# A change to a kernel

A Trainium2 kernel in raw Bass. Each change is traced through the code before it is run; then its result is given, and at the end why.

## The inputs

From the reference program:

~~~python
D_MODEL = 1024
BATCH = 1
SEQ = 256
DEPTH = 2
M_HEADS = 4
M_HEAD_DIM = 256
M_WIDTH = M_HEADS * M_HEAD_DIM
M_CHUNK = 128
CONV_WIDTH = 5
ATT_SLOTS = 8
ATT_HEAD_DIM = 64
ATT_PATTERNS = ((128, 1), (512, 4), (2048, 16))
N_PATTERNS = 3
ATT_HEADS = ATT_SLOTS * N_PATTERNS
ATT_WIDTH = ATT_HEADS * ATT_HEAD_DIM
ATT_OUT = ATT_SLOTS * ATT_HEAD_DIM
D_FF = -(-8 * D_MODEL // (3 * 256)) * 256
DN_ALPHA = (2 * DEPTH) ** 0.25
DN_BETA = (8 * DEPTH) ** -0.25
LN_EPS = 1e-5
NEG = -1e30
IN_SECTIONS = (2 * M_WIDTH, M_WIDTH, M_WIDTH, 4 * M_HEADS, 3 * ATT_WIDTH, 2 * D_MODEL)
N_IN = sum(IN_SECTIONS)
CTX_LEN = 256
GRID_W = 64
N_MIXERS = 4
MLP_HIDDEN = 4 * D_MODEL
N_MOD = 6
NORM_EPS = 1e-6
NEG_INF = -1e30
ATTN_HEADS = 16
ATTN_KV_HEADS = 4
ATTN_GROUP = ATTN_HEADS // ATTN_KV_HEADS
HEAD_DIM = D_MODEL // ATTN_HEADS
WINDOW = 128
ATTN_BLOCK = 128
ROPE_BASE = 10000.0
ROPE_AXIS_DIM = HEAD_DIM // 2
ROPE_FREQS = ROPE_AXIS_DIM // 2
GLA_HEADS = 4
GLA_VAL_DIM = D_MODEL
def setup_inputs(seed=0):
    out = dict(first_inputs(seed))
    for name, value in second_inputs(seed + 1).items():
        if name != "x":
            out[name + "_2"] = value
    return out
def setup_inputs(seed=0):
    import zlib
    import numpy as np
    out = dict(_drawn_inputs(seed))
    spreads = {}
    factors = {'conv_w': 5.326,
     'conv_b': 58.199,
     'gn_w': 8.0,
     'b_ada': 5.21,
     'g_pre_mix_2': 4.575,
     'g_post_mix_2': 6.206,
     'g_pre_mlp_2': 6.005,
     'g_post_mlp_2': 6.824,
     'attn_sink_2': 8.0,
     'gla_gate_bias_2': 3.632,
     'gla_g_norm_2': 40.021}
    for name, (base, spread) in spreads.items():
        noise = np.random.default_rng([zlib.crc32(name.encode()), seed]).standard_normal(out[name].shape)
        drawn = base * np.exp(spread * noise) if base else spread * noise
        out[name] = jnp.asarray(drawn.astype(out[name].dtype))
    for name, factor in factors.items():
        out[name] = (out[name] * factor).astype(out[name].dtype)
    return out
~~~

## The kernel

This version passes the check below. Parts that the changes do not touch are left out, as marked.

~~~python
import concourse.bass as bass
import concourse.mybir as mybir
import numpy as np
from contextlib import ExitStack
F32 = mybir.dt.float32
ALU = mybir.AluOpType
ACT = mybir.ActivationFunctionType
AX = mybir.AxisListType
P = 128
D = 1024
KD = D // P
T = 256
NT = T // P
DEPTH = 2
# ... lines 15 to 19 left out
M_HEADS, M_DIM = 4, 256
# ... lines 21 to 24 left out
A_WIDTH = NPAT * SLOTS * A_DIM
# ... lines 26 to 30 left out
COL_GATE = COL_O + M_WIDTH
COL_A = COL_GATE + 4 * M_HEADS
COL_GB = COL_A + 3 * A_WIDTH
RES = 2
SLOPES = np.exp2(-8.0 * np.arange(1, NPAT * SLOTS + 1, dtype=np.float32) / (NPAT * SLOTS)).astype(np.float32).reshape(NPAT, SLOTS)
RING = 7
# ... lines 37 to 39 left out
KH = KD // 2
# ... lines 41 to 82 left out
def half_panels():
    return [(l, w, k0 + h, half_of(k), c0, cols) for l, w, k0, k, c0, cols in PANELS for h in range(0, k, half_of(k))]
# ... lines 85 to 133 left out
    at, out = 0, {}
# ... lines 135 to 140 left out
M, ARENA = memory([("RING", RING * KH * PW), ("ADAW", ADA_SLOTS * 2 * CK), ("CROW", 3 * CK),
                   ("SMALL", SMALL2), ("CST", max(NCST, 2 * P + 3 * KH * T)),
                   ("ADAC", 6 * KD), ("ADACX", 6 * KD), ("COLS", 3 * KD), ("GROW", 2 * D),
                   ("H", NT * D), ("PAR", NPAR),
                   ("STAT", 32), ("GATE", 288), ("UT", KD * T), ("QK", 16 * T), ("SIG", KD * T), ("AQ", 12 * T),
                   ("AK", 12 * T), ("VM", NT * M_WIDTH), ("VA", NT * A_WIDTH), ("WORK", 12 * T)])
# ... lines 147 to 151 left out
STAGES = [*(f"layer {l}" for l in range(DEPTH)), "attn", "gla"]
def minis(n):
    return [(h, s) for h in range(M_HEADS) for s, lag in ((3, 5), (2, 4), (1, 3), (0, 1)) if n == 2 * h + lag]
# ... lines 155 to 158 left out
class Progress:
# ... lines 160 to 167 left out
    def drained(self, key):
        if key is None:
            return self.step()
        self.marks[Progress.phase, "drainer", key] = self.engine
        return self.step(key + " drained")
    def at(self, name):
        return self.marks.get((Progress.phase, self.engine, name), 1)
# ... lines 175 to 180 left out
    def of(self, phase, name):
        return self.marks.get((phase, self.engine, name), 1)
def program(nc, a, out, marks):
    with ExitStack() as ctx:
        def sem(name):
            return ctx.enter_context(nc.semaphore(name))
        arena = ctx.enter_context(nc.sbuf_tensor("arena", [P, ARENA], F32))
        banks = [ctx.enter_context(nc.psum_tensor(f"bank{i}", [P, 512], F32)) for i in range(8)]
        pe_of, act_of, dve_of = ({s: sem(f"{e}_done {s}") for s in STAGES} for e in ("pe", "act", "dve"))
        rows1_in, rows2_in = sem("rows1_in"), sem("rows2_in")
        panel_in = [sem(f"panel{i}_in") for i in range(RING)]
        panels_free = sem("panels_free")
        ada_in = [sem(f"ada{i}_in") for i in range(ADA_SLOTS)]
        start_in = [sem(f"start{ft}_in") for ft in range(KD)]
        ada_free = sem("ada_free")
        cst_in, out_done = sem("cst_in"), sem("out_done")
# ... lines 197 to 202 stand in the diff
        small_in, par2_in = sem("small_in"), sem("par2_in")
        row_out, row_in = sem("row_out"), sem("row_in")
        decay_out, decay_in = sem("decay_out"), sem("decay_in")
        gate_rows = nc.dram_tensor("gate_rows", (len(GATE_ROWS), D), F32).ap()
        decay_rows = nc.dram_tensor("decay_rows", (DEPTH, 4 * PW), F32).ap()
        PE, AC, DV = (Progress(n, marks) for n in ("pe", "act", "dve"))
        def area(start, *shape):
            n = int(np.prod(shape))
            v = arena[:, start:start + n]
            if len(shape) == 1:
                return v
            names = "abcd"[:len(shape)]
            return v.rearrange(f"p ({' '.join(names)}) -> p {' '.join(names)}", **dict(zip(names, shape)))
        ring = area(M["RING"], RING, KH, PW)
# ... lines 217 to 227 left out
        grow = area(M["GROW"], 2, D)
# ... lines 229 to 239 left out
        UT = area(M["UT"], KD, T)
        QK = area(M["QK"], 16, T)
        SIG = area(M["SIG"], KD, T)
        AQ = area(M["AQ"], 12, T)
        AK = area(M["AK"], 12, T)
# ... lines 245 to 247 left out
        VA = area(M["VA"], NT, A_WIDTH)
# ... lines 249 to 253 left out
        def by_residue(x):
            return x.rearrange("p (m r) -> p r m", r=RES)
        def in_classes(x):
            return x.rearrange("p (r m) -> p r m", r=RES)
# ... lines 258 to 319 left out
        g1 = G0 + 11264
# ... lines 321 to 329 left out
        gv_sums = {i: area(at, KH, T) for i, at in ((5, G0 + 1024), (6, G0 + 8192), (7, g1 + 2816), (4, g1 + 3840))}
# ... lines 331 to 338 left out
        def start_panel(q):
# ... lines 340 to 342 left out
            return area(M["QK"] + (n - 1) * 2 * CK if n < 6 else M["VA"] + (n - 6) * 2 * CK, 2, CK)
        def slot(n, k, cols):
            if cols == WIDE:
                return ring[:, n % RING, :, :].rearrange("p a b -> p (a b)").unsqueeze(1)
            return ring[:, n % RING, :k, :cols]
        def half_source(job, q):
            return a["w_ada"][job, q * HP:q * HP + HP, :].rearrange("(c p) k -> p c k", p=P)
        def settled(engine, stage):
            engine.wait_ge(pe_of[stage], PE.of(stage, "end"))
            engine.wait_ge(act_of[stage], AC.of(stage, "end"))
            engine.wait_ge(dve_of[stage], DV.of(stage, "end"))
        def combos(stage, nh):
            return [area(M["CST"] + 2 * P + KH * nh * i, KH, nh) for i in range(3)]
# ... lines 356 to 361 stand in the diff
        down_k = [half_of(min(KD, FFT - KD * kg)) for kg in range(3)]
        down_sum = area(M["SIG"], KH, 2 * P)
        down_at = {5: M["SIG"] + 1024, 6: M["SIG"] + 1536, 4: M["VA"] + 2048, 7: M["VA"] + 2560}
        down_out = area(M2["UT2"], KD, 2 * T)
        up_x = [UT[:, KH * j:KH * j + KH, P * n:P * n + P] for j in range(2) for n in range(2)]
        up_sums = {i: area(M["QK"] + KH * P * j, KH, P) for j, i in enumerate((5, 6, 7, 4))}
        UP = [(name, p) for p in range(5) for name in ("W1", "W3")]
        spare_sum = area(M["SIG"] + 1024, KH, 2 * P)
# ... lines 370 to 404 left out
        def tile(key):
            return banks[marks.get((Progress.phase, "bank", key), 0)]
        block = ctx.enter_context(nc.Block())
        @block.tensor
        def _(pe):
            st = {"next": 0, "tenant": {}, "held": set(), "panel": 0, "free": 0}
            def open_tile(key, b=None):
                if b is None:
                    b = st["next"]
                    while b in st["held"]:
                        b = (b + 1) % 8
                    st["next"] = (b + 1) % 8
                if b in st["tenant"]:
                    drained(*st["tenant"][b])
                st["tenant"][b] = key, Progress.phase
                marks[Progress.phase, "bank", key] = b
                return banks[b]
            def mm(out, lhsT, rhs, start=True, stop=True, done=None, t=False):
                if t:
                    ins = nc.tensor.transpose(out, lhsT, rhs)
                else:
                    ins = nc.tensor.matmul(out, lhsT, rhs, start=start, stop=stop)
                if done:
                    ins.then_inc(pe_done, PE.step(done + " full"))
                elif st["free"]:
                    ins.then_inc(panels_free, st["free"])
                    st["free"] = 0
            def panel(k=KD):
                w = []
                for h in range(0, k, half_of(k)):
                    n = st["panel"]
                    st["panel"] += 1
                    pe.wait_ge(panel_in[n % RING], 16 * (n // RING + 1))
                    w += [ring[:, n % RING, i, :] for i in range(half_of(k))]
                return w
            def wide():
                n = st["panel"]
                st["panel"] += 1
                pe.wait_ge(panel_in[n % RING], 16 * (n // RING + 1))
# ... lines 444 to 446 left out
            def drained(key, stage=None):
                stage = stage or Progress.phase
                who = marks.get((stage, "drainer", key))
                if who == "act":
                    pe.wait_ge(act_of[stage], AC.of(stage, key + " drained"))
                if who == "dve":
                    pe.wait_ge(dve_of[stage], DV.of(stage, key + " drained"))
            def feature_tiles(key, w, n, x, k=KD, cols=0):
                ps = open_tile(key)
                for j in range(2):
                    for i in range(k):
                        mm(ps[:, j * T:j * T + T], w[i][:, cols + (2 * n + j) * P:cols + (2 * n + j + 1) * P], x[:, i, :],
                           start=(i == 0), stop=(i == k - 1), done=key if j == 1 and i == k - 1 else None)
# ... lines 460 to 490 left out
            def pe_mini(h, s):
                if s == 0:
                    pe.wait_ge(act_done, AC.at("silu 7"))
                    ps = open_tile(f"S {h}")
                    for tt in range(NT):
                        for i in range(2):
                            mm(ps[:, tt * T:tt * T + T], QK[:, 2 * h + i, tt * P:tt * P + P], QK[:, 8 + 2 * h + i, :],
                               start=(i == 0), stop=(i == 1), done=f"S {h}" if tt and i else None)
                elif s == 1:
                    pe.wait_ge(dve_done, DV.at(f"P {h}"))
                    ps = open_tile(f"PTT {h}")
                    for j in range(4):
                        mm(ps[:, j * P:j * P + P], Pm[:, j % 2, (j // 2) * P:(j // 2) * P + P], ident, t=True,
                           done=f"PTT {h}" if j == 3 else None)
                elif s == 2:
                    pe.wait_ge(act_done, AC.at(f"PTT {h} drained"))
                    if h == 0:
                        for n in range(4):
                            pe.wait_ge(act_done, AC.at(f"VM {n} drained"))
                    ps = open_tile(f"HV {h}")
                    for tt in range(NT):
                        for i in range(NT):
                            mm(ps[:, tt * T:tt * T + T], PTm[:, i, tt * P:tt * P + P], VM[:, i, h * M_DIM:(h + 1) * M_DIM],
                               start=(i == 0), stop=(i == 1), done=f"HV {h}" if tt and i else None)
                else:
                    pe.wait_ge(dve_done, DV.at(f"hn {h}"))
                    ps = open_tile(f"HT {h}")
                    for j in range(4):
                        mm(ps[:, j * P:j * P + P], hn[:, j % 2, (j // 2) * P:(j // 2) * P + P], ident, t=True,
                           done=f"HT {h}" if j == 3 else None)
            pe.sem_inc(panels_free, RING)
            pe.wait_ge(cst_in, 16)
            for l in range(DEPTH):
                PE.start(f"layer {l}")
                stage = f"layer {l}"
                pe_done, act_done, dve_done = pe_of[stage], act_of[stage], dve_of[stage]
                if l:
                    pe.wait_ge(dve_of[f"layer {l - 1}"], DV.of(f"layer {l - 1}", "ln2 0"))
                    tile_transposes("T", 0)
# ... lines 530 to 541 left out
                else:
# ... lines 543 to 548 left out
                    pe.wait_ge(dve_of[f"layer {l - 1}"], DV.of(f"layer {l - 1}", "ln2 1"))
                    tile_transposes("T", 1)
                for k in range(KD):
# ... lines 552 to 562 left out
                    for n in range(4):
                        if k == 0:
                            tiles[o_keys[n]] = open_tile(o_keys[n])
                        for j in range(2):
                            c = M_WIDTH + (2 * n + j) * P
                            mm(tiles[o_keys[n]][:, j * T:j * T + T], wides[k][:, c:c + P], UT[:, k, :],
# ... lines 569 to 577 left out
                for tt in range(NT):
                    for i in range(KD):
                        mm(ps[:, tt * 16:tt * 16 + 16], UT[:, i, tt * P:tt * P + P], w_gate[:, i, :],
                           start=(i == 0), stop=(i == KD - 1), done="G" if tt == 1 and i == KD - 1 else None)
                for p in range(4):
                    w = panel()
                    for n in range(2):
                        feature_tiles(f"QK {2 * p + n}", w, n, UT)
                        if p == 0 and n == 1:
# ... lines 587 to 590 left out
                            for j, terms in enumerate(jobs):
                                for i, (m, tt) in enumerate(terms):
                                    lastt = i == len(terms) - 1
# ... lines 594 to 606 stand in the diff
                    for i in range(KD):
                        x = UT[:, i, tt * P:tt * P + P]
                        if g:
                            x = by_residue(UT[:, i, :])[:, tt, :]
                        mm(ps[:, :PW], x, w[i][:, :PW], start=(i == 0), stop=(i == KD - 1),
# ... lines 612 to 619 stand in the diff
                        for g, (c0, c1, k0) in enumerate(((0, T, 0), (T, T + P, tt * P), (T + P, T + 2 * P, tt * P))):
                            for e in range(2):
                                rows = slice(A_DIM * e, A_DIM * e + A_DIM)
                                mm(tiles[e][:, c0:c1], AQ[rows, 4 * g + u, tt * P:tt * P + P],
                                   AK[rows, 4 * g + u, k0:k0 + c1 - c0], done=keys[e] if g == 2 else None)
# ... lines 625 to 634 left out
                def values(u):
                    if u == 0:
                        for j in range(6):
                            pe.wait_ge(act_done, AC.at(f"VA {j} drained"))
# ... lines 639 to 1053 left out
            def gv(p, i):
                a11, a12, a21, a22 = quarters(gv_panel(p))
# ... lines 1056 to 1190 left out
        def _(act):
            def func(out, x, f, **kw):
                return nc.scalar.activation(out, x, f, **kw)
            def drain(key, out, f=ACT.Copy):
                return nc.scalar.activation(out, tile(key)[:, :out.free_size()], f)
# ... lines 1196 to 1203 left out
            def row_to_dram(stage, key, cols, made_in=None):
                act.wait_ge(dve_of[made_in or stage], DV.of(made_in or stage, "next " + key if made_in else key))
                act.dma_start(gate_rows[GATE_ROWS.index((stage, key))].rearrange("(k p) -> p k", p=P), cols,
                              allow_slow_non_contiguous=True).then_inc(row_out, 16)
            def row_to_all(stage, key, x, last=None):
                act.wait_ge(row_out, rows_by(stage, last or key))
                act.dma_start(grow[:, x, :], gate_rows[GATE_ROWS.index((stage, key))].partition_broadcast(P)).then_inc(row_in, 16)
# ... lines 1211 to 1238 left out
            def act_mini(h, s):
                if s == 0:
                    act.wait_ge(dve_done, DV.at(f"negmax {h}"))
                    for j in range(4):
                        func(Am[:, j // 2, j % 2, :], Am[:, j // 2, j % 2, :], ACT.Exp, bias=small[:, 1, j:j + 1]).then_inc(
                            act_done, AC.step())
                    func(small[:, 3, :], small[:, 2, :], ACT.Exp, scale=-1.0).then_inc(act_done, AC.step(f"exp {h}"))
                elif s == 1:
                    if h:
                        act.wait_ge(pe_done, PE.at(f"HV {h - 1} full"))
                    act.wait_ge(pe_done, PE.at(f"PTT {h} full"))
                    drain(f"PTT {h}", PTm[:, :, :].rearrange("p a b -> p (a b)")).then_inc(
                        act_done, AC.drained(f"PTT {h}"))
                elif s == 2:
                    root(f"head {h}")
# ... lines 1254 to 1259 left out
            for l in range(DEPTH):
                AC.start(f"layer {l}")
                stage = f"layer {l}"
                pe_done, act_done, dve_done = pe_of[stage], act_of[stage], dve_of[stage]
                if l == 0:
# ... lines 1265 to 1267 left out
                    for i in range(1, 4):
                        act.wait_ge(pe_done, PE.at(f"T {i} full"))
                        drain(f"T {i}", UT[:, 2 * i:2 * i + 2, :].rearrange("p a b -> p (a b)")).then_inc(
# ... lines 1271 to 1275 left out
                else:
                    act.wait_ge(dve_of[f"layer {l - 1}"], DV.of(f"layer {l - 1}", "cols T"))
                    tile_modulated("T", 0, (0, 1))
                    act.wait_ge(dve_of[f"layer {l - 1}"], DV.of(f"layer {l - 1}", "ln2 1"))
                    tile_modulated("T", 1, (0,))
                for nj in range(8):
                    if nj < 4:
                        act.wait_ge(pe_done, PE.at(f"O {nj} full"))
                        drain(f"O {nj}", SIG[:, 2 * nj:2 * nj + 2, :].rearrange("p a b -> p (a b)"), ACT.Sigmoid).then_inc(
                            act_done, AC.drained(f"O {nj}"))
                    else:
# ... lines 1287 to 1290 left out
                        drain(f"VM {n}", VM[:, n % 2, PW * (n // 2):PW * (n // 2) + PW]).then_inc(
# ... lines 1292 to 1300 left out
                row_to_dram(stage, "g1", adac[:, 2, :])
                for n in range(8):
                    act.wait_ge(dve_done, DV.at(f"conv {n}"))
                    func(QK[:, 2 * n:2 * n + 2, :].rearrange("p a b -> p (a b)"),
                        cbuf[:, 2 * (n % 2):2 * (n % 2) + 2, :].rearrange("p a b -> p (a b)"), ACT.Silu).then_inc(
                        act_done, AC.step(f"silu {n}"))
                    if n == 2:
                        act.wait_ge(dve_done, DV.at("decays"))
# ... lines 1309 to 1332 stand in the diff
                        act_done, AC.drained(f"VA {n}"))
                def exponentials_of(u):
                    for n in (2 * u, 2 * u + 1):
# ... lines 1336 to 1340 left out
                def turned(u):
                    for n in (2 * u, 2 * u + 1):
                        if u:
                            act.wait_ge(pe_done, PE.at(f"AV {u - 1} full"))
                        for b in range(2):
                            act.wait_ge(pe_done, PE.at(f"PT {n} {b} full"))
                            drain(f"PT {n} {b}", PT[n % 2][:, 2 * b:2 * b + 2, :].rearrange("p a b -> p (a b)")).then_inc(
                                act_done, AC.drained(f"PT {n} {b}"))
                def values(u):
                    act.wait_ge(pe_done, PE.at(f"AV {u} full"))
                    ps = tile(f"AV {u}")
                    func(by_residue(OAT[:, u, :]), in_classes(ps[:, :T]), ACT.Copy).then_inc(
                        act_done, AC.drained(f"AV {u}"))
                def opened(b, n):
                    name = ("GA", "GB")[b]
                    act.wait_ge(pe_done, PE.at(f"{name} {n} full"))
# ... lines 1357 to 1362 stand in the diff
                turned(0)
                exponentials_of(1)
                va(3)
# ... lines 1366 to 1390 left out
                def first_up(name, p):
# ... lines 1392 to 1394 left out
                    func(up_blocks(name, p)[1, 2], tile(f"{name} {p} 1")[:, :2 * P].rearrange("p (a b) -> p a b", a=2),
                        ACT.Copy).then_inc(act_done, AC.drained(f"{name} {p} 1"))
# ... lines 1397 to 1421 left out
                drain("W1 10", sg[:, 2, :], ACT.Silu).then_inc(act_done, AC.drained("W1 10"))
                def first_product(p):
                    act.wait_ge(pe_done, PE.at(f"W2 {p} {2 - p} 2 full"))
                    func(down_block(p, 1, 2), tile(f"W2 {p} A")[:, :2 * P].rearrange("p (a b) -> p a b", a=2),
                        ACT.Copy).then_inc(act_done, AC.step(f"W2 {p} copied"))
                if l == DEPTH - 1:
                    act.wait_ge(dve_done, DV.at("W3 10 drained"))
                    act.wait_ge(params_in, 16 + 32 * DEPTH)
# ... lines 1430 to 1759 left out
        def _(dve):
# ... lines 1761 to 1879 left out
            def panel_sums(name, n, i, after, wsum=wsum):
                a11, a12, a21, a22 = quarters(n)
                made = POOL_PANELS.get((Progress.phase, name))
                if made is not None and i == 5:
                    return
                if made is not None and i == 6:
                    dve.wait_ge(mlp_sums_made, 2 * made + 2)
                if i == 5:
                    for m in (n, n + 1):
                        dve.wait_ge(panel_in[m % RING], 16 * (m // RING + 1))
                    if after:
                        dve.wait_ge(pe_done, PE.at(f"{after} full"))
                    tt_(wsum, a21, a22, ALU.add).then_inc(dve_done, DV.step(f"{name} w5"))
                    dve.wait_ge(dve_done, DV.count)
                    tt_(a21, a11, a21, ALU.subtract).then_inc(dve_done, DV.step(f"{name} w7"))
                elif i == 6:
                    dve.wait_ge(pe_done, PE.at(f"{after} full"))
                    tt_(a11, wsum, a11, ALU.subtract).then_inc(dve_done, DV.step(f"{name} w6"))
                else:
                    dve.wait_ge(pe_done, PE.at(f"{after} full"))
                    dve.wait_ge(dve_done, DV.count)
                    tt_(a12, a12, a11, ALU.subtract).then_inc(dve_done, DV.step(f"{name} w3"))
            def token_sums(name, x, tcomb, again, T7=None):
                (b11, b12, b21, b22), (T1, T2, T4) = x, tcomb
                dve.wait_ge(dve_done, DV.count)
                if again:
                    tt_(T2, b12, b11, ALU.add).then_inc(dve_done, DV.step(f"{name} x6"))
                    marks[Progress.phase, "dve", f"{name} x7"] = DV.count
                    dve.wait_ge(dve_done, DV.count)
                    tt_(T1, b22, T2, ALU.subtract).then_inc(dve_done, DV.step(f"{name} x5"))
                else:
                    tt_(T1, b12, b11, ALU.subtract).then_inc(dve_done, DV.step(f"{name} x5"))
                    dve.wait_ge(dve_done, DV.count)
                    tt_(T2, b22, T1, ALU.subtract).then_inc(dve_done, DV.step(f"{name} x6"))
                    tt_(b12 if T7 is None else T7, b22, b12, ALU.subtract).then_inc(dve_done, DV.step(f"{name} x7"))
                dve.wait_ge(dve_done, DV.count)
                tt_(T4, T2, b21, ALU.subtract).then_inc(dve_done, DV.step(f"{name} x4"))
            def first_sum(name, c, read):
                dve.wait_ge(act_done, AC.at(f"{name} 1 drained"))
                dve.wait_ge(pe_done, PE.at(f"{name} 2 full"))
                tt_(c[1, 1], c[1, 2], read(2), ALU.add).then_inc(dve_done, DV.drained(f"{name} 2"))
                marks[Progress.phase, "dve", f"{name} c11"] = DV.count
            def product_sums(name, c, read):
                dve.wait_ge(pe_done, PE.at(f"{name} 6 full"))
                dve.wait_ge(dve_done, DV.count)
                tt_(c[1, 2], c[1, 2], read(6), ALU.add).then_inc(dve_done, DV.drained(f"{name} 6"))
                dve.wait_ge(dve_done, DV.count)
                dve.wait_ge(pe_done, PE.at(f"{name} 7 full"))
                tt_(c[2, 2], c[1, 2], read(7), ALU.add).then_inc(dve_done, DV.drained(f"{name} 7"))
                dve.wait_ge(dve_done, DV.count)
                dve.wait_ge(pe_done, PE.at(f"{name} 4 full"))
                tt_(c[2, 1], c[2, 2], read(4), ALU.subtract).then_inc(dve_done, DV.drained(f"{name} 4"))
                marks[Progress.phase, "dve", f"{name} c21"] = DV.count
                yield
                dve.wait_ge(pe_done, PE.at(f"{name} 5 full"))
                tt_(c[1, 2], c[1, 2], read(5), ALU.add).then_inc(dve_done, DV.step())
                tt_(c[2, 2], c[2, 2], read(5), ALU.add).then_inc(dve_done, DV.drained(f"{name} 5"))
                marks[Progress.phase, "dve", f"{name} c22"] = DV.count
                yield
                dve.wait_ge(pe_done, PE.at(f"{name} 3 full"))
                dve.wait_ge(dve_done, DV.count)
                tt_(c[1, 2], c[1, 2], read(3), ALU.add).then_inc(dve_done, DV.drained(f"{name} 3"))
                marks[Progress.phase, "dve", f"{name} c12"] = DV.count
# ... lines 1943 to 1973 left out
            def down_sums(p, kg, i):
                n = first_of[l, "w2"] + 2 * (3 * p + kg)
                name = f"W2 {p} {kg}"
                a11, a12, a21, a22 = quarters(n, down_k[kg])
                s1 = down_sum[:, :down_k[kg]]
                if i == 5:
                    for m in (n, n + 1):
                        dve.wait_ge(panel_in[m % RING], 16 * (m // RING + 1))
                    if (p, kg) != (0, 0):
                        dve.wait_ge(pe_done, PE.at(f"W2 {p} {kg - 1} 5 full" if kg else f"W2 0 2 5 full"))
                    tt_(s1, a21, a22, ALU.add).then_inc(dve_done, DV.step(f"{name} w5"))
                    dve.wait_ge(dve_done, DV.count)
                    tt_(a21, a11, a21, ALU.subtract).then_inc(dve_done, DV.step(f"{name} w7"))
                elif i == 6:
                    dve.wait_ge(pe_done, PE.at(f"{name} 1 full"))
                    tt_(a11, s1, a11, ALU.subtract).then_inc(dve_done, DV.step(f"{name} w6"))
                else:
                    dve.wait_ge(pe_done, PE.at(f"{name} 2 full"))
                    dve.wait_ge(dve_done, DV.count)
                    tt_(a12, a12, a11, ALU.subtract).then_inc(dve_done, DV.step(f"{name} w3"))
            def down_token_sums(p, kg):
# ... lines 1995 to 1997 left out
                if p:
# ... lines 1999 to 2001 left out
                    tt_(sums[5], b22, sums[6], ALU.subtract).then_inc(dve_done, DV.step(f"{name} x5"))
                else:
                    tt_(sums[5], b12, b11, ALU.subtract).then_inc(dve_done, DV.step(f"{name} x5"))
                    dve.wait_ge(dve_done, DV.count)
                    tt_(sums[6], b22, sums[5], ALU.subtract).then_inc(dve_done, DV.step(f"{name} x6"))
                    tt_(sums[7], b22, b12, ALU.subtract).then_inc(dve_done, DV.step(f"{name} x7"))
                dve.wait_ge(dve_done, DV.count)
                tt_(sums[4], sums[6], b21, ALU.subtract).then_inc(dve_done, DV.step(f"{name} x4"))
# ... lines 2010 to 2018 left out
            def down_products(p):
# ... lines 2020 to 2027 left out
                tt_(c[1, 1], c[1, 2], read(2), ALU.add).then_inc(dve_done, DV.drained(f"W2 {p} A"))
# ... lines 2029 to 2032 left out
                tt_(c[2, 1], c[2, 2], read(4), ALU.subtract).then_inc(dve_done, DV.step())
# ... lines 2034 to 2037 left out
            def down_gained(p, tt):
                z = down_out[:, 4 * p:4 * p + 4, tt * P:tt * P + P]
                x = H[:, tt, PW * p:PW * p + PW].rearrange("p (a b) -> p a b", a=4)
                g = grow[:, 1, PW * p:PW * p + PW].rearrange("p (a b) -> p a b", a=4)
                dve.wait_ge(dve_done, DV.count)
                tt_(z, z, g, ALU.mult).then_inc(dve_done, DV.step())
# ... lines 2044 to 2051 stand in the diff
                    dve.wait_ge(dve_done, DV.count)
                    V.reduce_max(small[:, 0, :].rearrange("p (d t) -> p d t", d=2), Am[:, :, :, :], AX.X).then_inc(
                        dve_done, DV.step())
                    dve.wait_ge(dve_done, DV.count)
                    tt_(small[:, 2, :].rearrange("p (d t) -> p d t", d=2), small[:, 0, :].rearrange("p (d t) -> p d t", d=2),
# ... lines 2057 to 2062 stand in the diff
                    for j in range(4):
                        stt(Am[:, j // 2, j % 2, :], ps[:, (j % 2) * T:(j % 2) * T + T], M_DIM ** -0.5,
                            Am[:, j // 2, j % 2, :], ALU.mult, ALU.mult, accum_out=small[:, 4, j:j + 1]).then_inc(
                            dve_done, DV.drained(f"S {h}" if j == 3 else None))
# ... lines 2067 to 2139 left out
            def normalise_affine(name, tt):
# ... lines 2141 to 2145 left out
                if tt == 0:
                    dve.wait_ge(prev_in, 16 * DEPTH)
                stt(H[:, tt, :], H[:, tt, :], mv[:, tt, 0:1], rows[:, 0, :], ALU.subtract, ALU.mult).then_inc(
# ... lines 2149 to 2162 left out
            for l in range(DEPTH):
                DV.start(f"layer {l}")
                stage = f"layer {l}"
                pe_done, act_done, dve_done = pe_of[stage], act_of[stage], dve_of[stage]
                turns = list(ADA_LATER)
                if l == 0:
# ... lines 2169 to 2175 left out
                    for ft in range(KD):
# ... lines 2177 to 2185 left out
                        if ft >= 2:
                            dve.wait_ge(act_done, AC.at(f"T {ft // 2} drained"))
                            dve.wait_ge(dve_done, DV.count)
                            ts(UT[:, ft, :], UT[:, ft, :], colA[:, ft:ft + 1], colB[:, ft:ft + 1], ALU.mult,
                               ALU.add).then_inc(dve_done, DV.step(f"mod {ft}"))
                else:
                    tile_modulated("T", 1, (1,))
                    dve.wait_ge(prev_in, l * 16)
                    affine("T")
                for q in turns[:ADA_EARLY[l]]:
                    ada_turn(q, [("ada", 0)])
# ... lines 2197 to 2202 stand in the diff
                    tt_(gz[:, tt, :], ps[:, tt * 16:tt * 16 + 16], bg_row, ALU.add).then_inc(
                        dve_done, DV.drained("G" if tt else None))
                dve.wait_ge(dve_done, DV.count)
# ... lines 2206 to 2208 left out
                stt(gw[:, 3, :], z, 0.0, gw[:, 2, :], ALU.min, ALU.subtract).then_inc(dve_done, DV.step("lf"))
                for n in range(8):
                    dve.wait_ge(pe_done, PE.at(f"QK {n} full"))
                    ps = tile(f"QK {n}")
                    if n >= 2:
                        dve.wait_ge(act_done, AC.at(f"silu {n - 2}"))
# ... lines 2215 to 2229 left out
                    if n == 1:
                        dve.wait_ge(pe_done, PE.at("CS full"))
                        ps = tile("CS")
                        for d in range(2):
                            cs = ps[:, d * 32:d * 32 + 32].rearrange("p (t g) -> p t g", t=NT)[:, :, 8 * d + 4:8 * d + 8]
                            tt_(aB[:, 0, d, :, :], gz[:, :, 8 * d:8 * d + 4], cs, ALU.subtract).then_inc(dve_done, DV.step())
# ... lines 2236 to 2239 left out
                if l == 0:
                    for i in (1, 2):
                        dve.wait_ge(act_done, AC.at(f"sigmoid {i}"))
# ... lines 2243 to 2252 stand in the diff
                        if u:
                            dve.wait_ge(pe_done, PE.at(f"PT {n - 2} 1 full"))
                        x = SC[n % 2]
# ... lines 2256 to 2272 left out
                beside = iter([(q, [("ada", 0)]) for q in ADA_TAIL] +
                              [(q, [("next", 0)] if l + 1 < DEPTH else [("next", 1), ("nextx", 2)]) for q in ADA_NEXT])
                def beside_mix(n):
                    for _ in range(n):
# ... lines 2277 to 2301 left out
                dve.wait_ge(row_in, rows_by(stage, "g1"))
# ... lines 2303 to 2373 left out
            def post(tag, at, tiles_, rows_used, rows_sem, n, after=None, evict=None, z=None, by_tile=False):
                gp, _, tmp, _ = norm_places(at)
# ... lines 2376 to 2421 left out
            def fast_mlp(tag, l, nh, between, post):
# ... lines 2423 to 2442 left out
                for at, (p, kg) in enumerate(steps):
# ... lines 2444 to 2459 left out
                    if (p, kg) == (1, 2 if nh == T else 3):
                        tiles_, rows_used, sem_, count, _ = post
# ... lines 2462 to 2476 left out
                tiles_, rows_used, _, _, after = post
# ... lines 2478 to 2737 left out
            dve.wait_ge(row_in, rows_by("gla", "g1"))
# ... lines 2739 to 2751 left out
        def _(sp):
# ... lines 2753 to 2756 left out
            for n, (l, w, k0, k, c0, cols) in enumerate(half_panels()):
# ... lines 2758 to 2763 left out
                sp.dma_start(slot(n, k, cols), src).then_inc(panel_in[n % RING], 16)
                if n == RING - 1:
                    sp.dma_start(cst[:, 4 * P:], a["consts"][:, 4 * P:]).then_inc(masks_in, 16)
                    sp.dma_start(area(M["SMALL"], SMALL2), a["small"]).then_inc(small_in, 16)
            for tt in range(NT):
                sp.wait_ge(dve_of["gla"], DV.of("gla", f"mlp out x {tt}"))
# ... lines 2770 to 2772 left out
        def _(pool):
# ... lines 2774 to 2776 left out
            jobs = [(l if q in ADA_LATER else l + 1, q) for l in range(DEPTH + 1) for q in ADA_LATER + ADA_NEXT]
            def weight_sums(l, at):
                n = first_of[l, "w1"] + 2 * at
                a11, a12, a21, a22 = quarters(n)
                for m in (n, n + 1):
                    pool.wait_ge(panel_in[m % RING], 16 * (m // RING + 1))
                if sum_before(at) is not None:
                    name, p = UP[sum_before(at)]
                    pool.wait_ge(pe_of[f"layer {l}"], PE.of(f"layer {l}", f"{name} {p} 5 full"))
                    pool.wait_ge(dve_of[f"layer {l}"], DV.of(f"layer {l}", f"{name} {p} w6"))
                else:
                    pool.wait_ge(dve_of[f"layer {l}"], DV.of(f"layer {l}", "y_m"))
                    pool.wait_ge(pe_of[f"layer {l}"], PE.of(f"layer {l}", "WA 3 full"))
# ... lines 2790 to 2795 stand in the diff
                    n = first_of[1, "w_mlp_in"] + 4 + 2 * at
                    a11, a12, a21, a22 = quarters(n)
                    for m in (n, n + 1):
                        pool.wait_ge(panel_in[m % RING], 16 * (m // RING + 1))
                    fifth = "mlp out 0 5" if before == "mlp out 0 3" else f"{before} 5"
                    pool.wait_ge(pe_of["gla"], PE.of("gla", f"{fifth} full"))
                    pool.wait_ge(dve_of["gla"], DV.of("gla", f"{before} w6"))
                    nc.gpsimd.tensor_tensor(wsum, a21, a22, ALU.add).then_inc(mlp_sums_made, 1)
                    pool.wait_ge(mlp_sums_made, 2 * at + 1)
                    nc.gpsimd.tensor_tensor(a21, a11, a21, ALU.subtract).then_inc(mlp_sums_made, 1)
            def value_sums(p):
                a11, a12, a21, a22 = quarters(gv_panel(p))
                for m in range(gv_panel(p), gv_panel(p) + 2):
                    pool.wait_ge(panel_in[m % RING], 16 * (m // RING + 1))
                if p:
                    pool.wait_ge(pe_of["gla"], PE.of("gla", "GV 0 5 full"))
                    pool.wait_ge(dve_of["gla"], DV.of("gla", "GV 0 w6"))
                else:
                    pool.wait_ge(pe_of["attn"], PE.of("attn", "end"))
                    pool.wait_ge(dve_of["attn"], DV.of("attn", "end"))
                nc.gpsimd.tensor_tensor(wsum, a21, a22, ALU.add).then_inc(gv_sums_made, 1)
# ... lines 2817 to 2822 stand in the diff
                    for at in range(len(UP)):
                        weight_sums(0, at)
                if 48 <= n < 54:
# ... lines 2826 to 2830 left out
def host_layout(inputs):
# ... lines 2832 to 2835 left out
    w_in = f["w_in"]
    one, zero = np.ones(D, np.float32), np.zeros(D, np.float32)
    params, prev = [], [(one, zero)]
    for l in range(DEPTH):
        prev.append((f["ln2_g"][l], f["ln2_b"][l]))
    for l in range(DEPTH):
        params.append(np.concatenate([
# ... lines 2843 to 2845 left out
            np.moveaxis(w_in[l][:, COL_GATE:COL_A].reshape(KD, P, 16), 0, 1).reshape(P, -1),
# ... lines 2847 to 2887 left out
    for _ in range(2):
# ... lines 2889 to 2894 left out
~~~

## The check

Each version is built for the chip and then run in the instruction-level simulator with its race detector on. The run must end, and the outputs must be finite and agree with the reference within bounds. A version can fail by a data race, a semaphore race, a deadlock, NaN or inf, wrong values, a read of memory that it has not written, or a refusal by the build. The simulator fills memory that was never written with NaN and refuses most reads of bytes that still belong to an earlier tile.

## Change 1, to the kernel above

~~~diff
--- before.py
+++ after.py
@@ -197,6 +197,7 @@
         x_in = [sem(f"x{tt}_in") for tt in range(NT)]
         c_in = [sem(f"c{i}_in") for i in range(2)]
         up_sums_made, gv_sums_made = sem("up_sums_made"), sem("gv_sums_made")
+        aqk_sums_made = sem("aqk_sums_made")
         mlp_sums_made = sem("mlp_sums_made")
         masks_in, first_free = sem("masks_in"), sem("first_free")
         params_in, prev_in, ranks_in = sem("params_in"), sem("prev_in"), sem("ranks_in")
@@ -356,6 +357,23 @@
         wsum = area(M["CROW"], KH, 2 * P)
         first_of = {(l, w): min(n for n, j in enumerate(half_panels()) if j[:2] == (l, w))
                     for l in range(2) for w in ("w_mlp_in", "w_mlp_out", "w1", "w2", "w_gla") if l == 0 or w != "w_gla"}
+        aqk_first = {l: min(n for n, j in enumerate(half_panels()) if j[:2] == (l, "w_in") and j[4] == COL_A) for l in range(DEPTH)}
+        aqk_sum = area(M["VA"] + 2048, KH, 2 * P)
+        aqk_tokens = {i: area(M["GROW"] + KH * P * j, KH, P) for j, i in enumerate((5, 6, 7, 4))}
+        def aqk_made(l, p, i):
+            return 2 * (6 * l + p) + (1 if i == 5 else 2)
+        def aqk_blocks(p):
+            x = (AQ if p < 3 else AK)[:, 4 * (p % 3):4 * (p % 3) + 4, :]
+            if p == 3:
+                return {(i, m): x[:, 2 * i - 2:2 * i, P * (m - 1):P * m] for i in (1, 2) for m in (1, 2)}
+            x = x.rearrange("p a (r s) -> p a r s", r=RES)
+            s = P // RES
+            return {(i, m): x[:, 2 * i - 2:2 * i, :, s * (m - 1):s * m] for i in (1, 2) for m in (1, 2)}
+        def aqk_tile(p, i):
+            ps = tile(f"AQ {p} {i}")[:, :2 * P]
+            if p == 3:
+                return ps.rearrange("p (a b) -> p a b", a=2)
+            return ps.rearrange("p (a s r) -> p a r s", a=2, r=RES)
         def quarters(n, kh=KH):
             a, b = ring[:, n % RING, :kh], ring[:, (n + 1) % RING, :kh]
             return a[:, :, :2 * P], b[:, :, :2 * P], a[:, :, 2 * P:], b[:, :, 2 * P:]
@@ -594,13 +612,33 @@
                                     mm(ps[:, j * 16:j * 16 + 16], m, lf[:, tt, :], start=(i == 0), stop=lastt,
                                        done="CS" if j == 3 and lastt else None)
                     release(w)
+                def aqk(p, i):
+                    q = quarters(aqk_first[l] + 2 * p)
+                    w, x = {1: (q[0], up_x[0]), 2: (q[1], up_x[2]), 4: (q[3], aqk_tokens[4]), 5: (aqk_sum, aqk_tokens[5]),
+                            7: (q[2], aqk_tokens[7]), 6: (q[0], aqk_tokens[6]), 3: (q[1], up_x[3])}[i]
+                    key = f"AQ {p} {i}"
+                    ps = open_tile(key)
+                    if i in (4, 5, 6, 7):
+                        pe.wait_ge(dve_done, DV.at(f"A x{i}"))
+                    if i in (5, 7):
+                        pe.wait_ge(aqk_sums_made, aqk_made(l, p, i))
+                    if i in (6, 3):
+                        pe.wait_ge(dve_done, DV.at(f"AQ {p} w{i}"))
+                    for e in range(2):
+                        for k in range(KH):
+                            mm(ps[:, e * P:e * P + P], w[:, k, e * P:e * P + P], x[:, k, :], start=(k == 0), stop=(k == KH - 1),
+                               done=key if e and k == KH - 1 else None)
                 for p in range(6):
                     w = panel()
-                    for n in range(2):
-                        feature_tiles(f"AQK {2 * p + n}", w, n, UT)
-                        for h, s in minis(2 * p + n):
-                            pe_mini(h, s)
+                    for i in (1, 2, 4, 5):
+                        aqk(p, i)
+                    for h, s in minis(2 * p):
+                        pe_mini(h, s)
+                    for i in (7, 6, 3):
+                        aqk(p, i)
                     release(w)
+                    for h, s in minis(2 * p + 1):
+                        pe_mini(h, s)
                 def va(j, w):
                     g, tt = j // 2, j % 2
                     ps = open_tile(f"VA {j}")
@@ -612,8 +650,7 @@
                            done=f"VA {j}" if i == KD - 1 else None)
                 def scores(u):
                     if u == 0:
-                        for n in range(6, 12):
-                            pe.wait_ge(act_done, AC.at(f"AQK {n} drained"))
+                        pe.wait_ge(dve_done, DV.at("AQ 5 c12"))
                     for tt in range(NT):
                         keys = [f"SC {2 * u + e} {tt}" for e in range(2)]
                         tiles = [open_tile(k) for k in keys]
@@ -1309,24 +1346,20 @@
                         act.dma_start(decay_rows[l].rearrange("(c p) -> p c", p=P), decay_cols,
                                       allow_slow_non_contiguous=True).then_inc(decay_out, 16)
                     if n == 4:
-                        row_to_all(stage, "g1", 0)
                         act.wait_ge(decay_out, 16 * (l + 1))
                         act.dma_start(DR.rearrange("p h s -> p (h s)"), decay_rows[l].partition_broadcast(P)).then_inc(decay_in, 16)
-                for n in range(12):
-                    x, m = (AQ, n) if n < 6 else (AK, n - 6)
-                    if n == 6 and l == 0:
+                for p in range(6):
+                    if p == 3 and l == 0:
                         act.wait_ge(dve_done, DV.at("conds"))
-                    act.wait_ge(pe_done, PE.at(f"AQK {n} full"))
-                    ps = tile(f"AQK {n}")
-                    if n in (6, 7):
-                        drain(f"AQK {n}", x[:, 2 * m:2 * m + 2, :].rearrange("p a b -> p (a b)")).then_inc(
-                            act_done, AC.drained(f"AQK {n}"))
-                    else:
-                        for e in range(2):
-                            func(in_classes(x[:, 2 * m + e, :]), by_residue(ps[:, e * T:e * T + T]), ACT.Copy).then_inc(
-                                act_done, AC.drained(f"AQK {n}" if e else None))
-                    for h, s in minis(n):
-                        act_mini(h, s)
+                    act.wait_ge(pe_done, PE.at(f"AQ {p} 1 full"))
+                    c, ps = aqk_blocks(p)[1, 2], aqk_tile(p, 1)
+                    for e in range(2):
+                        func(c[:, e], ps[:, e], ACT.Copy).then_inc(act_done, AC.drained(f"AQ {p} 1" if e else None))
+                    if p < M_HEADS:
+                        act_mini(p, 0)
+                    for h, s in minis(2 * p) + minis(2 * p + 1):
+                        if s:
+                            act_mini(h, s)
                 def va(n):
                     act.wait_ge(pe_done, PE.at(f"VA {n} full"))
                     drain(f"VA {n}", VA[:, n % 2, PW * (n // 2):PW * (n // 2) + PW]).then_inc(
@@ -1357,6 +1390,7 @@
                     drain(f"{name} {n}", sg[:, 2 * (n % 2) + b, :], ACT.Sigmoid).then_inc(
                         act_done, AC.drained(f"{name} {n}"))
                 va(0)
+                row_to_all(stage, "g1", 0)
                 exponentials_of(0)
                 va(1)
                 va(2)
@@ -2044,8 +2078,11 @@
                 dve.wait_ge(dve_done, DV.count)
                 stt(x, x, ALPHA, z, ALU.mult, ALU.add).then_inc(dve_done, DV.step())
                 dve.wait_ge(dve_done, DV.count)
-            def dve_mini(h, s):
-                if s == 0:
+            def decay_weights(h):
+                if h == 0:
+                    dve.wait_ge(act_done, AC.at("silu 7"))
+                    dve.wait_ge(decay_in, 16 * (l + 1))
+                if True:
                     dve.wait_ge(dve_done, DV.count)
                     row = DR[:, h, :].rearrange("p (d s) -> p d s", d=2).unsqueeze(2).to_broadcast([P, 2, NT, T])
                     tt_(Am[:, :, :, :], row, masks[:, :, :, :], ALU.add).then_inc(dve_done, DV.step())
@@ -2057,6 +2094,8 @@
                         aB[:, 1, :, :, h], ALU.add).then_inc(
                         dve_done, DV.step())
                     ts(small[:, 1, :], small[:, 0, :], -1.0, None, ALU.mult).then_inc(dve_done, DV.step(f"negmax {h}"))
+            def dve_mini(h, s):
+                if s == 0:
                     dve.wait_ge(pe_done, PE.at(f"S {h} full"))
                     ps = tile(f"S {h}")
                     dve.wait_ge(act_done, AC.at(f"exp {h}"))
@@ -2197,6 +2236,7 @@
                     if q == 11:
                         gate("g1")
                 turns = turns[ADA_EARLY[l]:]
+                token_sums("A", up_x, [aqk_tokens[i] for i in (5, 6, 4)], False, aqk_tokens[7])
                 dve.wait_ge(pe_done, PE.at("G full"))
                 ps = tile("G")
                 for tt in range(NT):
@@ -2243,10 +2283,19 @@
                         tt_(crow[:, i, :D], crow[:, i, :D], csig[i], ALU.mult).then_inc(
                             dve_done, DV.step("conds" if i == 2 else None))
                     dve.wait_ge(masks_in, 16)
-                dve.wait_ge(act_done, AC.at("silu 7"))
-                dve.wait_ge(decay_in, 16 * (l + 1))
-                for n in range(12):
-                    for h, s in minis(n):
+                for p in range(6):
+                    key = f"AQ {p}"
+                    dve.wait_ge(aqk_sums_made, aqk_made(l, p, 7))
+                    panel_sums(key, aqk_first[l] + 2 * p, 6, f"{key} 1", aqk_sum)
+                    panel_sums(key, aqk_first[l] + 2 * p, 3, f"{key} 2")
+                    first_sum(key, aqk_blocks(p), lambda i: aqk_tile(p, i))
+                    if p < M_HEADS:
+                        decay_weights(p)
+                    for h, s in minis(2 * p):
+                        dve_mini(h, s)
+                    for _ in product_sums(key, aqk_blocks(p), lambda i: aqk_tile(p, i)):
+                        pass
+                    for h, s in minis(2 * p + 1):
                         dve_mini(h, s)
                 for u in range(SLOTS // 2):
                     for n in (2 * u, 2 * u + 1):
@@ -2790,6 +2839,19 @@
                 nc.gpsimd.tensor_tensor(up_sum(at), a21, a22, ALU.add).then_inc(up_sums_made, 1)
                 pool.wait_ge(up_sums_made, made(l, at, 5))
                 nc.gpsimd.tensor_tensor(a21, a11, a21, ALU.subtract).then_inc(up_sums_made, 1)
+            def aqk_sums(l, p):
+                n = aqk_first[l] + 2 * p
+                a11, a12, a21, a22 = quarters(n)
+                for m in (n, n + 1):
+                    pool.wait_ge(panel_in[m % RING], 16 * (m // RING + 1))
+                if p:
+                    pool.wait_ge(pe_of[f"layer {l}"], PE.of(f"layer {l}", f"AQ {p - 1} 5 full"))
+                    pool.wait_ge(dve_of[f"layer {l}"], DV.of(f"layer {l}", f"AQ {p - 1} w6"))
+                else:
+                    pool.wait_ge(dve_of[f"layer {l}"], DV.of(f"layer {l}", "A x4"))
+                nc.gpsimd.tensor_tensor(aqk_sum, a21, a22, ALU.add).then_inc(aqk_sums_made, 1)
+                pool.wait_ge(aqk_sums_made, aqk_made(l, p, 5))
+                nc.gpsimd.tensor_tensor(a21, a11, a21, ALU.subtract).then_inc(aqk_sums_made, 1)
             def mlp_sums():
                 names = [f"mlp in {p}" for p in range(1, MLP // PW)] + [f"mlp out {p} {kg}" for p in range(2) for kg in range(4)]
                 for at, (before, name) in enumerate(zip(names, names[1:])):
@@ -2817,6 +2879,11 @@
                 pool.wait_ge(gv_sums_made, 2 * p + 1)
                 nc.gpsimd.tensor_tensor(a21, a11, a21, ALU.subtract).then_inc(gv_sums_made, 1)
             for n, (job, q) in enumerate(jobs + [(DEPTH + 1, q) for q in ADA_LATER]):
+                if n in (13, 37):
+                    aqk_sums(n // 24, 0)
+                if n in (14, 38):
+                    for p in range(1, 6):
+                        aqk_sums(n // 24, p)
                 if n in (74, 78):
                     value_sums((n - 74) // 4)
                 if n == 26:
~~~

### Trace

1. Hunks in order.
 - New semaphore `aqk_sums_made`.
 - New names: `aqk_sum` at VA+2048, `aqk_tokens` over GROW, `aqk_made`, `aqk_blocks`, `aqk_tile`.
 - PE: twelve `AQK` tiles become 6×7 products `AQ p i`. Minis are split around products 7, 6, 3, and `release(w)` moves ahead of the odd minis.
 - PE `scores`: six ACT waits become one DVE wait.
 - ACT: the `g1` row load moves after `va(0)`. ACT drains only `AQ p 1`, and `act_mini(p, 0)` comes before the other minis.
 - DVE: `decay_weights` is split off from `dve_mini`. `token_sums("A", ...)` is added before the `G full` wait, and the six-panel loop replaces the minis loop.
 - Pool: `aqk_sums`, called at n = 13, 14, 37, 38.

2. Space. GROW is 2·1024 = 2048 floats, and four token tiles of 4·128 = 512 fill it exactly. VA is 2·1536 = 3072, and `aqk_sum` takes 4·256 = 1024 at 2048..3071. No growth and no overrun.

3. Algebra. `quarters` gives a11, a12 (second K half), a21 (second output half), a22. `up_x` gives b11, b12 (later tokens), b21, b22.
 - w5 = a21+a22, w7 = a11−a21, w6 = w5−a11, w3 = a12−w6; x5 = b12−b11, x6 = b22−x5, x7 = b22−b12, x4 = x6−b21.
 - PE pairs 1:(a11,b11), 2:(a12,b21), 3:(w3,b22), 4:(a22,x4), and 5, 6, 7 with their own sums. `product_sums` forms c12 = P1+P6, c22 = c12+P7, c21 = c22−P4, then adds P5 to both and P3 to c12. This is the seven-product scheme with the right signs.
 - `T7` is passed, so `b12` in UT survives for VA.

4. Layout. Old tiles 6 and 7 were undivided, which is p = 3. For the others, token 2s+r goes to r·128+s. Block m takes s from 64(m−1), matching `"p (a s r) -> p a r s"`. DVE operands have at most three free dimensions, like the existing `Am` add. Legal by that measure; ACT goes one `e` at a time.

5. Panel sums. For l=0, p=0 the Pool counts are 1, 2; for p=3 they are 7, 8; for l=1, p=5 they are 23, 24. Only Pool increments the semaphore.
 - Can w6 overwrite a11 while Pool reads it for w7? DVE first does `dve.wait_ge(aqk_sums_made, aqk_made(l, p, 7))`, and PE's read is closed by `AQ p 1 full`.
 - Can w3 overwrite a12 early? It waits for `AQ p 2 full`.
 - Can Pool overwrite `aqk_sum` for p+1 early? It waits for `AQ p 5 full` and `AQ p w6`.
 - Is the ring slot freed early? The free rides on the next matmul after product 3, which waited for w3, and product 7 waited for Pool. Closed.

6. Banks and deadlock, for middle p. PE opens 1, 2, 4, 5, HV(p−2), 7, 6, 3, HT(p−2), PTT(p−1), S(p): 11 tiles over 8 banks.
 - S(p) needs product 4 drained. DVE does that after 6 and 7, which PE issued before S.
 - Product 3 needs S(p−1), drained at the end of DVE trip p−1.
 - Trip p+1 needs 5, HV, 7, 6, 3 drained, all in DVE trip p or by the head's own drains.
 - ACT waits for `negmax p` in `act_mini(p, 0)`; DVE issues `decay_weights(p)` before the product sums and before (p−2,2). No circle among printed waits.

7. Minis. Even n = 2p gives (p−2,2); odd gives (p−2,3), (p−1,1), (p,0). ACT keeps that order for s > 0. `decay_weights(p)` now precedes DVE's (p−1,1) and (p−2,2). Does either read `Am` or `small` of an older head? For s=2, the passing order already ran (h+1,0) before (h,2), so its `small` was overwritten then too. For s=1 the DVE lines, if there are any, are left out; open.

8. Pool position. At n = 13 Pool waits for `A x4`, which follows DVE's early ada turns; 13 jobs are issued by then. The ada constants and some turns are left out, so no circle is shown.

9. Tokens versus the row load. ACT's `row_to_all(stage, "g1", 0)` now follows `VA 0 full`, and PE issues VA 0 after every `AQ` product. The Trainium skill's TensorE page says matmuls complete in program order, so x5 and x6 have been read. ACT's later `va(3)` and `va(5)` over `aqk_sum` are covered alike. DVE's w6 read is ahead of PE's product 6, which waits for it.

10. AQ/AK writes. DVE now writes these. Is an older ACT use overrun? `first_sum` waits for `{name} 1 drained`, which follows silu 7 on ACT. `scores` waits for `AQ 5 c12`, the last sum. Closed.

11. Inputs of `token_sums("A", up_x, ...)`. It reads all of UT (four blocks, K halves × token halves). Its opening wait is `dve.wait_ge(dve_done, DV.count)`, which covers DVE's own work only. Who writes UT?
 - Layer 1: ACT runs `tile_modulated("T", 0, (0, 1))` and `tile_modulated("T", 1, (0,))`; DVE runs only `tile_modulated("T", 1, (1,))`. So three of four parts come from ACT.
 - Layer 0: DVE modulates `ft >= 2` in place after waiting for ACT's drains. Who finishes ft 0 and 1 is left out.

12. Does something order ACT's layer-1 writes before DVE's reads? Between them DVE issues its own modulate, `prev_in`, `affine("T")`, early ada turns and perhaps `gate("g1")`.
 - The first printed wait that would carry it is `dve.wait_ge(pe_done, PE.at("G full"))`, since G's matmuls read all of UT. That comes on the line after `token_sums`.
 - `affine` rewrites H, which PE's transposes read; what that needs is PE, not ACT's PSUM drains. Its body, `tile_modulated` and `ada_turn` are left out.
 - ACT and DVE run apart; the Trainium skill's overview page states that engines synchronise only through semaphores. `ln2 1` is DVE→ACT, the wrong direction.
 So on printed lines, b11 and b21 (ACT's part 0 of T) and the (1,0) part are read with nothing ordering them after their write.

13. Weighing. Panel sums, banks and row moves close. The UT read ahead of `G full` is the only new access without a printed closing wait. It is an unordered read after write on SBUF, certain for the race detector unless an unseen helper waits for ACT. Any DVE use of `Am` at s=1 (step 7) and Pool's place (step 8) rank below. The forecast is a data race on UT at `token_sums`, with real doubt left because three helper bodies are not printed.

Verdict before the run: it fails with a data race (chance of passing: 42 in 100).

### Result

The version failed with a data race.

~~~text
RaceCondition: Single-core race (core 0)
READ(arena) without proper synchronization with prior op WRITE(arena) which is Activation instruction #7, but this READ is only synchronized with Activation instructions through #6.
Prior Instruction I-8626 : ACT Activation wait:S[dve_done layer 0]>=20 out=[dt.float32@arena_set+29734:[[52366, 128], [1, 256]]] in=[dt.float32@bank0_set:[[512, 128], [1, 256]], dt.float32@arena_set+25022:[[52366, 128], [1, 1]], dt.float32@arena_set+25014:[[52366, 128], [1, 1]], 0] func=ActivationFunctionType.Identity  update:S[act_done layer 0]++1
Current Instruction I-10438 : DVE TensorTensor wait:S[dve_done layer 0]>=76 out=[dt.float32@arena_set+25038:[[52366, 128], [1, 512]]] in=[dt.float32@arena_set+29862:[[52366, 128], [256, 4], [1, 128]], dt.float32@arena_set+29734:[[52366, 128], [256, 4], [1, 128]]] op=AluOpType.subtract  update:S[dve_done layer 0]++1
~~~

## Trying a fix

Steps 11 to 13 found it. In layer 0, ACT instruction #7 writes UT from 29734; the x5 subtract reads b11 there and b12 at 29862, synchronized only through #6. `token_sums` must follow `G full`: G's matmuls read all of UT, so that existing wait covers both layers.

~~~diff
--- before.py
+++ after.py
@@ -2237,6 +2237,6 @@
                         gate("g1")
                 turns = turns[ADA_EARLY[l]:]
+                dve.wait_ge(pe_done, PE.at("G full"))
                 token_sums("A", up_x, [aqk_tokens[i] for i in (5, 6, 4)], False, aqk_tokens[7])
-                dve.wait_ge(pe_done, PE.at("G full"))
                 ps = tile("G")
                 for tt in range(NT):
~~~

G's matmuls read every block of UT after its writers, so the wait carries those writes to DVE. No count or space changes. Pool now reaches `A x4` only after `G full`; a circle would need G to depend on a later Pool job, which no printed line shows. Any left-out DVE lines for s=1, which `decay_weights` now precedes, could hold a second fault on `Am` or `small`. Chance of passing: 77 in 100.

The patched version passed the check.

The pass confirms that `G full`, placed ahead of `token_sums`, orders the reads of UT in both layers; it was not run on a chip. The waits that put G's matmuls behind the writers of UT stand partly in left-out lines, so for that link the argument rests on the pass. The patch cures the fault. It holds the token sums until G's matmuls are done, so their overlap with G is given up. The doubt about `Am` and `small` rested on left-out lines; the check met no such fault. No other place to mend shows.

## Why change 1 failed

The rule: a read of SBUF needs a wait that carries the other engine's last write, and a wait on DVE's own counter adds no ACT write beyond those that DVE had already waited for. It follows from the code and the message; the Trainium skill's overview adds that engines synchronise only by semaphores and that unsynchronised access is a real hazard. Before the change, the only DVE reads of UT printed ahead of `G full` were layer 0's in-place modulates of `ft >= 2`, each behind a wait for ACT's drain.

A chip could read stale UT, though the wait printed on ACT's write is `dve_done` >= 20, well below the 76 on the read, so the write may usually land first (not run).

The trace in hindsight. The forecast was right, by the right cause; steps 11 and 12 decided it. Step 12 argued from layer 1; the message met the fault first in layer 0, at a writer that step 11 left open ("Who finishes ft 0 and 1 is left out"); for ft 0 the message names ACT. Recounts hold: 4·512 = 2048, counts 1, 2, 7, 8, 23, 24, and 11 tiles. Steps 7, 8 and 12 rested partly on left-out bodies; the patched version keeps the order of step 7 and the Pool places of step 8, and it passed, so the doubts of steps 7 and 8 close for the check.

To carry over. When a change lets an engine read a shared buffer earlier than before, find for each writer of that buffer, in each layer, the wait that carries its last write; a wait on the reader's own counter covers no write of another engine that the reader had not already waited for.
